# A change to a kernel

A Trainium2 kernel in raw Bass. Each change is traced through the code before it is run; then its result is given, and at the end why.

## The inputs

From the reference program:

~~~python
D_MODEL = 1024
BATCH = 1
SEQ = 1024
DEPTH = 2
N_META = 16
CHUNK = 64
META_PAD = CHUNK - N_META
D_MIX = D_MODEL
LRU_WIDTH = D_MIX // 2
LRU_HEADS = 8
LRU_HEAD_DIM = LRU_WIDTH // LRU_HEADS
LRU_C = 8.0
CONV_WIDTH = 4
CONV_LEFT = 2
CONV_RIGHT = CONV_WIDTH - 1 - CONV_LEFT
GLA_WIDTH = D_MIX - LRU_WIDTH
GLA_HEADS = 4
GLA_DV = GLA_WIDTH // GLA_HEADS
GLA_DK = GLA_DV // 2
GLA_RANK = 16
GLA_GATE_NORM = 16.0
D_FF = 4 * D_MODEL
EPS = 1e-6
IN_WIDTHS = [LRU_WIDTH, LRU_WIDTH,
             GLA_HEADS * GLA_DK, GLA_HEADS * GLA_DK,
             GLA_WIDTH, GLA_WIDTH,
             GLA_RANK, GLA_RANK]
D_IN = int(sum(IN_WIDTHS))
IN_SPLITS = [int(s) for s in np.cumsum(IN_WIDTHS)[:-1]]
kernel_name = "bidir_hymba_rglru_gla_block"
_drawn_inputs = setup_inputs
def setup_inputs(seed: int = 0) -> dict:
    key = jax.random.key(seed)
    ks = iter(jax.random.split(key, 40))
    nrm = lambda shape, scale: jax.random.normal(next(ks), shape, jnp.float32) * scale
    gain = lambda shape: 1.0 + nrm(shape, 0.05)
    def lam(shape):
        u = jax.random.uniform(next(ks), shape, jnp.float32, 0.9, 0.999)
        s = u ** (1.0 / LRU_C)
        return jnp.log(s) - jnp.log1p(-s)
    L = DEPTH
    return {
        "x": nrm((BATCH, SEQ, D_MODEL), 1.0),
        "meta_tokens": nrm((N_META, D_MODEL), 1.0),
        "norm_mix_pre": gain((L, D_MODEL)),
        "norm_mix_post": gain((L, D_MODEL)),
        "norm_mlp_pre": gain((L, D_MODEL)),
        "norm_mlp_post": gain((L, D_MODEL)),
        "w_in": nrm((L, D_MODEL, D_IN), D_MODEL ** -0.5),
        "conv_w": nrm((L, CONV_WIDTH, LRU_WIDTH), CONV_WIDTH ** -0.5),
        "conv_b": nrm((L, LRU_WIDTH), 0.01),
        "lru_wa_f": nrm((L, LRU_HEADS, LRU_HEAD_DIM, LRU_HEAD_DIM), LRU_HEAD_DIM ** -0.5),
        "lru_ba_f": nrm((L, LRU_WIDTH), 0.01),
        "lru_wx_f": nrm((L, LRU_HEADS, LRU_HEAD_DIM, LRU_HEAD_DIM), LRU_HEAD_DIM ** -0.5),
        "lru_bx_f": nrm((L, LRU_WIDTH), 0.01),
        "lru_lambda_f": lam((L, LRU_WIDTH)),
        "lru_wa_b": nrm((L, LRU_HEADS, LRU_HEAD_DIM, LRU_HEAD_DIM), LRU_HEAD_DIM ** -0.5),
        "lru_ba_b": nrm((L, LRU_WIDTH), 0.01),
        "lru_wx_b": nrm((L, LRU_HEADS, LRU_HEAD_DIM, LRU_HEAD_DIM), LRU_HEAD_DIM ** -0.5),
        "lru_bx_b": nrm((L, LRU_WIDTH), 0.01),
        "lru_lambda_b": lam((L, LRU_WIDTH)),
        "gla_wg_f": nrm((L, GLA_RANK, GLA_HEADS * GLA_DK), GLA_RANK ** -0.5),
        "gla_bg_f": nrm((L, GLA_HEADS * GLA_DK), 0.1),
        "gla_wg_b": nrm((L, GLA_RANK, GLA_HEADS * GLA_DK), GLA_RANK ** -0.5),
        "gla_bg_b": nrm((L, GLA_HEADS * GLA_DK), 0.1),
        "gla_head_norm": gain((L, GLA_WIDTH)),
        "w_out": nrm((L, D_MIX, D_MODEL), D_MIX ** -0.5),
        "w_mlp_up": nrm((L, D_MODEL, D_FF), D_MODEL ** -0.5),
        "w_mlp_down": nrm((L, D_FF, D_MODEL), D_FF ** -0.5),
    }
def setup_inputs(seed=0):
    import zlib
    import numpy as np
    out = dict(_drawn_inputs(seed))
    spreads = {}
    factors = {'lru_ba_f': 51.006,
     'lru_bx_f': 34.426,
     'lru_ba_b': 47.313,
     'lru_bx_b': 31.446,
     'gla_bg_f': 3.101,
     'gla_bg_b': 3.131}
    for name, (base, spread) in spreads.items():
        noise = np.random.default_rng([zlib.crc32(name.encode()), seed]).standard_normal(out[name].shape)
        drawn = base * np.exp(spread * noise) if base else spread * noise
        out[name] = __import__('jax').numpy.asarray(drawn.astype(out[name].dtype))
    for name, factor in factors.items():
        out[name] = (out[name] * factor).astype(out[name].dtype)
    return out
~~~

## The kernel

This version passes the check below. Parts that the changes do not touch are left out, as marked.

~~~python
import concourse.bass as bass
from concourse import mybir
from contextlib import ExitStack
from dataclasses import dataclass
L = 2
D = 1024
N_META, SEQ = 16, 1024
NT = N_META + SEQ
NB, BN = 3, 348
NP = NB * BN
KT = D // 128
LW, LT = 512, 4
# ... lines 13 to 15 left out
F_TILES, GROUPS, GT = 32, 8, 4
# ... lines 17 to 19 left out
U_OUT, U_MLP = 20, 28
UNITS = U_MLP + 8 * GROUPS
# ... lines 22 to 33 left out
J_O, J_MLP = 44, 52
NJ = J_MLP + 12 * GROUPS
SET_JOBS = ((NJ + 1) // 2, NJ // 2)
def u_x(t): return 3 * t
def u_gate(t): return 3 * t + 1
def u_v(t): return 3 * t + 2
U_Q, U_K, U_SG = 12, 14, 16
# ... lines 41 to 47 stand in the diff
FIRST = 3
X_PER = LT + HEADS + 2 * NX
ROW_PARTS = ((0, 4), (6, 4), (4, 2))
NR = HEADS * len(ROW_PARTS)
def squares_read(n):
    n -= SQ_RING
    n += n % QT == QT - 1
    return n + 1 - n // QT
@dataclass(frozen=True)
class Tokens:
    nb: int
    bn: int
    first: int
    n: int
    @property
    def pieces(self):
        return self.nb * QT
    def cols(self, b):
        return slice(b * self.bn, (b + 1) * self.bn)
    def used(self, b):
        return slice(b * self.bn, min((b + 1) * self.bn, self.n))
    def width(self, b):
        return min(self.bn, self.n - b * self.bn)
    def all(self):
# ... lines 72 to 92 stand in the diff
    f32, f32r, bf16, u8 = mybir.dt.float32, mybir.dt.float32r, mybir.dt.bfloat16, mybir.dt.uint8
    ALU, ACT = mybir.AluOpType, mybir.ActivationFunctionType
    h_mid = nc.dram_tensor("h_mid", (L, KT, 128, NP), f32, kind="Internal").ap()
    ctx = ExitStack()
    with ctx:
        def sb(name, shape, dt=f32):
            return ctx.enter_context(nc.sbuf_tensor(name, shape, dt))
        def sem(name):
            return ctx.enter_context(nc.semaphore(name))
# ... lines 102 to 105 left out
        ones = sb("ones", [128, 128])
# ... lines 107 to 123 left out
        acc = at("acc", [128, NP], A_ACC)
        T = [at("T0", [128, NP], A_T), at("T1", [128, NP], A_T + 1), at("T2", [128, NP], A_T + 2), at("T3", [128, NP], A_T3)]
# ... lines 126 to 155 left out
        Y = at("Y", [128, KT, NP], A_QK)
        act_hi = at("act_hi", [128, GT, NP], A_YL, f32r)
        act_lo = at("act_lo", [128, GT, NP], A_SG, f32r)
        assert 4 * 2 * 4 * 128 <= TB and 4 * NC * HEADS * DV <= 5 * TB and 4 * NC * 4 * DV <= 5 * TB
        wslots = (w_hl[:, 0], w_hl[:, 1], w_third, w_fourth, *w_out)
        banks = ctx.enter_context(nc.psum_tensor("banks", [128, 8, 512], f32))
# ... lines 162 to 170 left out
        def late_square(t, q):
            return late_sq[q % 2][:, t.cols(q // 2 % t.nb)]
        def sum_bank(l, norm, b):
            return banks[:, 6 + sum_index(l, norm, b) % 2, 0:of_norm(l, norm).bn]
        w_loaded = [sem(f"w_loaded{i}") for i in range(2)]
        w_rounded = sem("w_rounded")
        w_ready = sem("w_ready")
# ... lines 178 to 182 left out
        x_loaded = [sem(f"x_loaded{n}") for n in range(2 * NB)]
        mm_done = sem("mm_done")
        ps_free = [sem("ps_free_a"), sem("ps_free_b")]
# ... lines 186 to 206 left out
        sq_y, acc_done = sem("sq_y"), sem("acc_done")
        hold_loaded = [sem(f"hold_loaded{i}") for i in range(3)]
        block_done, block_free = sem("block_done"), sem("block_free")
        y_scaled, y_new = sem("y_scaled"), sem("y_new")
        h_stored = sem("h_stored")
        act_sq, a_hi, a_lo = sem("act_sq"), sem("a_hi"), sem("a_lo")
# ... lines 213 to 217 left out
        def done(l, j):
            return l * NJ + j + 1
        def freed(l, j):
            return l * SET_JOBS[j % 2] + j // 2 + 1
        block = ctx.enter_context(nc.Block())
        @block.sync
        def _(sp):
            sp.sem_inc(w_ready, 2)
            for s in (mm_done, *ps_free, ylru_done, lru_h, a_lo):
                sp.sem_inc(s, FIRST)
            sp.dma_start(par[:, :, 0:N_LOADED], params).then_inc(par_loaded, 16)
            sp.sem_inc(sum_read, 2)
            def pair(l, i):
                for s in range(2):
                    sp.wait_ge(w_ready, (l * PAIRS + i) * 2 + s + 1)
                    sp.dma_start(w_raw[:, s], w_units[l, i * 2 + s]).then_inc(w_loaded[s], 16)
            for l in range(L):
                pair(l, 0)
                if l > 0:
                    sp.wait_ge(mm_done, FIRST + done(l - 1, J_SG[0]))
# ... lines 238 to 248 left out
        def _(pool):
            nc.gpsimd.memset(ones[:, :], 1.0).then_inc(const_step, 1)
# ... lines 251 to 254 left out
            nc.gpsimd.memset(reset[:, 0:NT + 1:C], 0.0).then_inc(const_step, 1)
            nc.gpsimd.affine_select(out=ident[:, :], in_=ident[:, :], compare_op=ALU.not_equal, fill=1.0,
                                    base=0, pattern=[[-1, 128]], channel_multiplier=1).then_inc(const_step, 1)
            nc.gpsimd.memset(T[0][0:C, 0:C], 1.0).then_inc(const_step, 1)
# ... lines 259 to 265 left out
            def split(l, i, s, before, slot):
                unit = (l * PAIRS + i) * 2 + s
                pool.wait_ge(w_loaded[s], 16 * (l * PAIRS + i + 1))
                pool.wait_ge(mm_done, FIRST + before)
# ... lines 270 to 272 left out
                nc.gpsimd.tensor_tensor(slot[:, 1], w_raw[:, s], slot[:, 0].bitcast(f32), ALU.subtract).then_inc(w_ready, 1)
            def split_pair(l, i, before0, before1, slots=(0, 1)):
                for s, before in ((0, before0), (1, before1)):
                    split(l, i, s, before, wslots[slots[s]])
# ... lines 277 to 284 left out
            def split_gates(l, t):
                pool.wait_ge(gatew_loaded, 16 * (l * LT + t + 1))
                pool.wait_ge(mm_done, FIRST + (done(l, j_lru(t - 1, 3)) if t > 0 else l * NJ))
                pool.sem_inc(waited_pool, 1)
                nc.gpsimd.tensor_scalar(gates_hl[:, 0], gates_raw[:, :, :], 1.0, 1.0, ALU.mult, ALU.mult).then_inc(gates_hi, 1)
                pool.wait_ge(gates_hi, l * LT + t + 1)
                nc.gpsimd.tensor_tensor(gates_hl[:, 1], gates_raw[:, :, :], gates_hl[:, 0].bitcast(f32), ALU.subtract)\
                    .then_inc(gates_ready, 1)
# ... lines 293 to 299 stand in the diff
                pool.wait_ge(zgw_loaded, 16 * (l + 1))
                pool.sem_inc(waited_pool, 1)
                nc.gpsimd.tensor_scalar(zg_hl[:, :, 0], zg_raw[:, :, :], 1.0, 1.0, ALU.mult, ALU.mult).then_inc(zgw_step, 1)
# ... lines 303 to 328 left out
                split_pair(l, U_MLP // 2, done(l, J_O + 2), done(l, J_O + 3), (4, 5))
                split(l, U_MLP // 2 + 1, 0, done(l, J_O + 4), wslots[0])
                pool.wait_ge(x_lo, l * X_PER + NX + LT + HEADS + behind_mixer(l).pieces)
                split(l, U_MLP // 2 + 1, 1, done(l, J_O + 5), wslots[1])
                downs(l, 0, done(l, j_up(0, 2)), done(l, j_up(0, 3)))
                with pool.Fori(1, GROUPS - 1) as g:
                    ups(l, g)
# ... lines 336 to 343 stand in the diff
                for n, (wp, xp) in enumerate(((w[0], xs[0]), (w[0], xs[1]), (w[1], xs[0]))):
                    for b in range(t.nb):
                        ins = nc.tensor.matmul(out[:, b, 0:t.width(b)], wp, xp[:, t.used(b)],
                                               start=first and n == 0, stop=last and n == 2)
                return ins
            def wslot(s, k):
                return wslots[s][:, 0, k, :], wslots[s][:, 1, k, :]
            def xtile(k):
                return X[:, k, 0, :], X[:, k, 1, :]
            def take_set(l, j):
                pe.wait_ge(ps_free[j % 2], FIRST + l * SET_JOBS[j % 2] + j // 2)
            def unit_job(l, unit, s, jp, jx):
                pe.wait_ge(w_ready, l * UNITS + unit + 3)
                pe.wait_ge(ps_free[jp % 2], FIRST + l * SET_JOBS[jp % 2] + jx)
                t = behind_mixer(l)
                for k in range(KT):
                    ins = product(ps(jp, t=t), wslot(s, k), xtile(k), k == 0, k == KT - 1, t)
                ins.then_inc(mm_done, 1)
            def take_sum_bank(l, norm, b):
                pe.wait_ge(sum_read, sum_index(l, norm, b) + 1)
            def add_piece(l, norm, n, sbase):
                t, b, first, last = of_norm(l, norm), n // QT, n % QT == 0, n % QT == QT - 1
                if first:
                    take_sum_bank(l, norm, b)
                if sbase == 0:
                    pe.wait_ge(sq_added, n + 1)
                    nc.tensor.matmul(sum_bank(l, norm, b), ones[:, :], sq(t, n)[:, 0, :], start=first, stop=last)\
                        .then_inc(sum_done if last else sq_read, 1)
# ... lines 372 to 374 left out
                nc.tensor.matmul(sum_bank(l, norm, b), ones[:, :], sq(t, n)[:, 1, :], start=False, stop=last)\
                    .then_inc(sum_done if last else sq_read, 1)
            def first_pair(l, norm, unit, j, slots, xbase, sbase, last_sum):
# ... lines 378 to 385 left out
                for n in range(t.pieces):
                    m, b = piece(n)
                    late = b == t.nb - 1
                    lag = [k - QT for k in (m, m + 1) if k >= QT] if late else [m, m + 1]
                    if n == 0:
                        pe.wait_ge(w_ready, l * UNITS + unit + 3)
                        take_set(l, j)
                    pe.wait_ge(x_hi, xbase + n + 1)
                    for k in (m, m + 1):
                        hi_passes(0, b, k)
                    if n == 0:
                        pe.wait_ge(w_ready, l * UNITS + unit + 1 + 3)
# ... lines 398 to 401 left out
                    pe.wait_ge(x_lo, xbase + n + 1)
                    for k in (m, m + 1):
                        first = lo_pass(0, b, k)
                    if n == t.pieces - 1:
                        first.then_inc(mm_done, 1)
                    for k in lag:
                        lo_pass(1, b, k)
                    if n == (2 if t is FULL else 1) and last_sum:
                        row_sum(*last_sum)
                for k in range(QT, KT):
                    hi_passes(1, t.nb - 1, k)
                for k in range(QT, KT):
# ... lines 414 to 443 stand in the diff
                pe.wait_ge(xc_split, l * LT + t + 1)
                for n in range(4):
                    j = j_lru(t, n)
                    take_set(l, j)
                    product(ps(j), (gates_hl[:, 0, n, :], gates_hl[:, 1, n, :]), (xc_hl[:, 0, :], xc_hl[:, 1, :]), True, True)\
                        .then_inc(mm_done, 1)
            def decays(l, n):
                pe.wait_ge(decayw_loaded, 16 * (l + 1))
                pe.wait_ge(ps_free[J_ZG % 2], FIRST + freed(l, J_ZG))
# ... lines 453 to 456 left out
                ins.then_inc(mm_done, 1)
            def down_unit(l, g, i):
                s, t = i % 2, behind_mixer(l)
                pe.wait_ge(w_ready, l * UNITS + U_MLP + 8 * g + 4 + i + 3)
                order = ((0, (0, 1, 2)), (1, (0, 1)), (0, (3,)), (1, (2, 3))) if i == 0 else ((0, range(GT)), (1, range(GT)))
                for m, ks in order:
                    jp = j_down(0, 2 * i + m)
                    if ks[0] == 0:
                        pe.wait_ge(ps_free[jp % 2], FIRST + l * SET_JOBS[jp % 2] + 6 * g + jp // 2)
                    for k in ks:
                        if i == 0 and m == 0:
                            pe.wait_ge(a_hi, l * F_TILES + GT * g + k + 1)
                            pe.wait_ge(a_lo, FIRST + l * F_TILES + GT * g + k + 1)
                        ins = product(ps(jp, t=t), wslot(s, m * 4 + k), (act_hi[:, k, :], act_lo[:, k, :]),
                                      k == 0, k == GT - 1, t)
                    if ks[-1] == 3:
                        ins.then_inc(mm_done, 1)
            def chunk(c):
                return slice(c * C, (c + 1) * C)
            def to_rows(l, h, part):
                n = h * len(ROW_PARTS) + part
                if part == 0:
                    pe.wait_ge(ps_free[j_v(h) % 2], FIRST + freed(l, j_v(h)))
                if n >= 2:
                    pe.wait_ge(vtok_ready, l * NR + n - 1)
                first, count = ROW_PARTS[part]
# ... lines 483 to 485 left out
            def unit_with(l, unit, j, hooks):
                pe.wait_ge(w_ready, l * UNITS + unit + 3)
                take_set(l, j)
                for k in range(KT):
                    ins = product(ps(j), wslot(1 - unit % 2, k), xtile(k), k == 0, k == KT - 1)
                    if k == KT - 1:
                        ins.then_inc(mm_done, 1)
                    for work, args in hooks.get(k, ()):
                        work(l, *args)
            def gla(l, xbase):
# ... lines 496 to 560 left out
                def squares(c):
                    pe.wait_ge(osq_ready, l * NC + c + 1)
                    if c >= 1:
                        pe.wait_ge(ss_log, l * NC + c)
                    nc.tensor.matmul(banks[:, 3, 0:HEADS * C], ones[:, :], ki[:, :, chunk(c)], start=True, stop=True)\
                        .then_inc(g_ss, 1)
                def gate_part(h, k):
                    if k == 0:
                        pe.wait_ge(w_ready, l * UNITS + U_SG + h + 3)
                        take_set(l, J_SG[h])
                    ins = product(ps(J_SG[h]), wslot(1 - h % 2, k), xtile(k), k == 0, k == KT - 1)
                    if k == KT - 1:
                        ins.then_inc(mm_done, 1)
                def out_part(s, k):
                    pe.wait_ge(x_lo, xbase + NX + k + 1)
# ... lines 576 to 584 left out
                for c in range(NC):
# ... lines 586 to 591 left out
                    elif c == 7:
                        pe.wait_ge(w_ready, l * UNITS + U_OUT + 3)
# ... lines 594 to 601 left out
                pe.wait_ge(w_ready, l * UNITS + U_OUT + 1 + 3)
# ... lines 603 to 606 left out
                for k in range(LT, KT):
                    for s in range(2):
                        ins = out_part(s, k)
                        if k == KT - 1:
                            ins.then_inc(mm_done, 1)
            pe.wait_ge(const_ready, 1)
            pe.wait_ge(banks_zeroed, 2)
            for l in range(L):
                xbase = l * X_PER
# ... lines 616 to 623 left out
                ins.then_inc(mm_done, 1)
# ... lines 625 to 632 left out
                unit_with(l, U_Q, J_Q[0], {})
                decays(l, 3)
                unit_with(l, U_Q + 1, J_Q[1], {})
                rows = [(to_rows, (h, p)) for h in range(HEADS) for p in range(len(ROW_PARTS))]
# ... lines 637 to 645 stand in the diff
                for i in range(4):
                    down_unit(l, 0, i)
                with pe.Fori(1, GROUPS - 1) as g:
                    for i in range(GT):
                        unit_job(l, U_MLP + 8 * g + i, i % 2, J_MLP + i, (J_MLP + i) // 2 + 6 * g)
                    for i in range(4):
                        down_unit(l, g, i)
# ... lines 653 to 664 stand in the diff
                act.wait_ge(sum_done, sum_index(l, norm, b) + 1)
                nc.scalar.activation(rs[:, of_norm(l, norm).cols(b)], sum_bank(l, norm, b), ACT.Ln, scale=1.0 / D, bias=eps[:, 0:1])\
                    .then_inc(sum_read, 1)
            def inv_root(l, norm, b):
                act.wait_ge(sum_read, sum_index(l, norm, b) + 3)
                r = rs[:, of_norm(l, norm).cols(b)]
                nc.scalar.activation(r, r, ACT.Exp, scale=-0.5).then_inc(rs_ready, 1)
            def split_hi_and_square(l, gain, n, read, t):
# ... lines 673 to 679 left out
                nc.scalar.activation(sq(t, n), Y[:, m:m + 2, t.cols(b)], ACT.Square).then_inc(sq_h, 1)
            def last_sum(l, norm):
                log_mean(l, norm, of_norm(l, norm).nb - 1)
                inv_root(l, norm, of_norm(l, norm).nb - 1)
            def stream(dram, n, t):
                m, b = piece(n)
                return dram[m:m + 2, :, t.first + b * t.bn:t.first + (b + 1) * t.bn].rearrange("k p n -> p k n")
            def load_old(n, source, t):
                act.dma_start(h_old(t, n), stream(source, n, t)).then_inc(hold_loaded[n % 3], 16)
            def square_out(l, m, j, phase):
# ... lines 690 to 709 stand in the diff
                def root(norm, b):
                    log_mean(l, norm, b)
                    inv_root(l, norm, b)
                def new_piece(n):
                    m, b = piece(n)
                    act.wait_ge(y_new, total(pieces, l, phase) + n + 1)
                    if not last:
                        split_hi_and_square(l + phase, (P_GMLP, P_GMIX)[phase], n, (l * 2 + phase + 1) * NB * (QT - 1), t)
                    if n + 3 < t.pieces and not last:
                        load_old(n + 3, source, t)
# ... lines 720 to 734 stand in the diff
                    new_piece(3)
                    new_piece(4)
                    log_mean(l, norm + 1, 0)
                    new_piece(5)
                    new_piece(6)
                    inv_root(l, norm + 1, 0)
                    new_piece(7)
# ... lines 742 to 759 left out
            def load_x(n):
                tiles, c = slice(n % 2 * 4, n % 2 * 4 + 4), FULL.cols(n // 2)
                act.dma_start(Y[:, tiles, c], x_in[tiles, :, c].rearrange("k p n -> p k n")).then_inc(x_loaded[n], 16)
# ... lines 763 to 771 left out
            for n in range(NX):
                if n % 2 == 0:
                    act.wait_ge(x_loaded[n // 2], 16)
# ... lines 775 to 781 left out
            for l in range(L):
                xbase = l * X_PER + NX
                last_sum(l, PRE_MIX)
                nc.scalar.preload_act_table_set("sigmoid_and_others")
                for t in range(LT):
                    for n, (out, bias) in enumerate(((lr[:, 0], P_BAF), (li[:, 0], P_BXF), (lr[:, 1], P_BAB), (li[:, 1], P_BXB))):
                        j = j_lru(t, n)
                        if n == 0:
                            act.wait_ge(ylru_done, FIRST + l * LT + t)
                        act.wait_ge(mm_done, FIRST + done(l, j))
                        nc.scalar.activation(blk(out), ps(j), ACT.Sigmoid, bias=par[:, l, bias + t:bias + t + 1])\
                            .then_inc(ps_free[j % 2], 1)
                    for d in range(2):
                        act.wait_ge(ps_free[j_lru(t, 2 * d) % 2], FIRST + freed(l, j_lru(t, 2 * d)))
# ... lines 796 to 802 left out
                    for d in range(2):
                        act.wait_ge(lru_a, (l * LT + t) * 2 + d + 1)
                        nc.scalar.activation(lr[:, d, 0:NT], la[:, d, 0:NT], ACT.Square).then_inc(lru_a2, 1)
                    act.wait_ge(ps_free[j_gate(t) % 2], FIRST + freed(l, j_gate(t)))
                    nc.scalar.activation(gg[:, t, 0:NT], gg[:, t, 0:NT], ACT.Gelu_apprx_tanh).then_inc(gelu_done, 1)
                    for d in range(2):
                        act.wait_ge(lru_v, (l * LT + t) * 2 + d + 1)
                        nc.scalar.activation(lt_[:, d, 0:NT], lt_[:, d, 0:NT], ACT.Sqrt).then_inc(lru_root, 1)
# ... lines 811 to 838 left out
                act.wait_ge(ylru_done, FIRST + (l + 1) * LT)
# ... lines 840 to 850 left out
                def silu(h):
                    act.wait_ge(ps_free[J_SG[h] % 2], FIRST + freed(l, J_SG[h]))
                    nc.scalar.activation(sg[:, h, 0:NT], sg[:, h, 0:NT], ACT.Silu).then_inc(silu_done, 1)
                def scores_out(c):
                    bank = 4 if c == 0 else 6
                    act.wait_ge(g_s, l * NC + c + 1)
                    nc.scalar.activation(by_rows(ki[0:C, :, c * C:(c + 1) * C]),
                                         banks[0:C, bank:bank + 2, 0:2 * C].rearrange("p r (j c) -> p r j c", j=2), ACT.Copy).then_inc(p_fwd, 1)
# ... lines 859 to 870 left out
                def lru_hi(t):
                    if t == 0:
                        act.wait_ge(mm_done, FIRST + done(l, J_SG[3]))
                    nc.scalar.activation(X[:, t, 0, 0:out.n], gg[:, t, out.valid()], ACT.Copy).then_inc(x_hi, 1)
                def out_square(c):
                    act.wait_ge(g_o, l * NC + c + 1)
                    nc.scalar.activation(by_rows(ki[:, :, c * C:(c + 1) * C]),
                                         banks[:, 4:6, 0:2 * C].rearrange("p r (j c) -> p r j c", j=2), ACT.Square).then_inc(osq_ready, 1)
# ... lines 879 to 910 left out
                head_hi(3)
                act.wait_ge(x_lo, xbase + LT + HEADS)
                if l > 0:
# ... lines 914 to 920 stand in the diff
                def hidden(g, i):
                    jp, c = J_MLP + i, out.all()
                    act.wait_ge(ps_free[jp % 2], FIRST + l * SET_JOBS[jp % 2] + 6 * g + jp // 2 + 1)
                    if i >= 2:
                        act.wait_ge(a_lo, FIRST + l * F_TILES + g * GT + i - 1)
                    else:
                        act.wait_ge(a_lo, FIRST + l * F_TILES + g * GT)
                    nc.scalar.activation(T[2 + i % 2][:, c], T[i % 2][:, c], ACT.Square).then_inc(act_sq, 1)
                    act.wait_ge(act_sq, l * F_TILES + g * GT + i + 1)
                    nc.scalar.activation(act_hi[:, i, c], T[2 + i % 2][:, c], ACT.Copy).then_inc(a_hi, 1)
# ... lines 931 to 933 left out
                act.wait_ge(h_stored, 16 * (2 * NX * l + out.pieces))
                if l < L - 1:
                    for n in range(3):
                        load_old(n, h_mid[l], out)
                for i in range(GT):
                    hidden(GROUPS - 1, i)
                if l == L - 1:
                    for n in range(2 * out.nb):
# ... lines 942 to 950 stand in the diff
        @block.vector
        def _(dve):
            V = nc.vector
            def scaled_out(l, jp, jx, jd, out, rows=128, factor=None):
                dve.wait_ge(mm_done, FIRST + jd)
                if factor is None:
# ... lines 957 to 959 left out
                                                 op0=ALU.mult, op1=ALU.mult)
                ins.then_inc(ps_free[jp % 2], 1)
            def add_square(l, phase, m):
# ... lines 963 to 980 stand in the diff
                    ins = V.tensor_tensor(y, out, y, ALU.add) if add else V.tensor_copy(y, out)
                    ins.then_inc(ps_free[j % 2], 1)
# ... lines 983 to 989 stand in the diff
                else:
                    dve.wait_ge(mm_done, FIRST + done(l, j))
                y, out = Y[:, KT - late + u, t.cols(b)], banks[:, q % BANKS, 0:t.bn]
                ins = V.tensor_tensor(y, out, y, ALU.add) if add else V.tensor_copy(y, out)
                ins.then_inc(block_free if b < t.nb - 1 else ps_free[j % 2], 1)
            def add_halves(n):
                dve.wait_ge(sq_h, n + 1)
                s = sq(FULL, n)
                V.tensor_tensor(s[:, 0, :], s[:, 0, :], s[:, 1, :], ALU.add).then_inc(sq_added, 1)
            def split_lo(l, gain, n, xbase, t):
                m, b = piece(n)
                dve.wait_ge(x_hi, xbase + n + 1)
                for k in range(2):
                    ins = V.scalar_tensor_tensor(out=X[:, m + k, 1, t.cols(b)], in0=Y[:, m + k, t.cols(b)],
                                                 scalar=par[:, l, gain + m + k:gain + m + k + 1],
# ... lines 1005 to 1014 stand in the diff
                    y = Y[:, m:m + 2, c]
                    if m == 0:
                        dve.wait_ge(rs_ready, sum_index(l, POST_MIX + 2 * phase, b) + 1)
# ... lines 1018 to 1024 stand in the diff
                        old = h_old(t, n)
                    for k in range(2):
# ... lines 1027 to 1033 stand in the diff
                        block_out(l, phase, b, u, add)
# ... lines 1035 to 1040 stand in the diff
                out(0, range(1, late))
# ... lines 1042 to 1054 stand in the diff
                    new_piece(2)
                    out(2, second)
                    sums(2, first)
                    new_piece(3)
                    sums(2, second)
                    for n in range(4, NX):
                        new_piece(n)
                if not last:
                    split_lo(*next_gain, t.pieces - 1, xbase, t)
            for b in (NB - 1, 2 * NB - 1):
                V.memset(banks[:, b, FULL.width(NB - 1):BN], 0.0).then_inc(banks_zeroed, 1)
# ... lines 1066 to 1097 left out
            for l in range(L):
                xbase = l * X_PER + NX
                def root_in(t):
                    for d in range(2):
                        n = (l * LT + t) * 2 + d
                        dve.wait_ge(lru_root, n + 1)
                        V.tensor_tensor(li[:, d, 0:NT], li[:, d, 0:NT], lt_[:, d, 0:NT], ALU.mult).then_inc(lru_u, 1)
                def scans(t):
                    for d in range(2):
# ... lines 1107 to 1112 left out
                        V.tensor_tensor_scan(h, a, u, 0.0, ALU.mult, ALU.add).then_inc(lru_h, 1)
                def lru_result(t):
                    dve.wait_ge(lru_h, FIRST + (l * LT + t) * 2 + 2)
                    V.tensor_tensor(lr[:, 0, 0:NT], lr[:, 0, 0:NT], lr[:, 1, 0:NT], ALU.add).then_inc(lru_sum, 1)
                    dve.wait_ge(lru_sum, l * LT + t + 1)
                    dve.wait_ge(gelu_done, l * LT + t + 1)
                    V.tensor_tensor(gg[:, t, 0:NT], lr[:, 0, 0:NT], gg[:, t, 0:NT], ALU.mult).then_inc(ylru_done, 1)
                def branch_in(t):
                    scaled_out(l, j_x(t), 0, done(l, j_x(t)), blk(xb[:, 2:2 + NP]))
                    dve.wait_ge(ps_free[j_x(t) % 2], FIRST + freed(l, j_x(t)))
                    V.memset(xb[:, 2 + NT:2 + NP], 0.0).then_inc(branch_end, 1)
# ... lines 1124 to 1404 left out
~~~

## The check

Each version is built for the chip and then run in the instruction-level simulator with its race detector on. The run must end, and the outputs must be finite and agree with the reference within bounds. A version can fail by a data race, a semaphore race, a deadlock, NaN or inf, wrong values, a read of memory that it has not written, or a refusal by the build. The simulator fills memory that was never written with NaN and refuses most reads of bytes that still belong to an earlier tile.

## Change 1, to the kernel above

~~~diff
--- before.py
+++ after.py
@@ -41,7 +41,7 @@
 def j_up(g, i): return J_MLP + 12 * g + i
 def j_down(g, m): return J_MLP + 12 * g + GT + m
 PRE_MIX, POST_MIX, PRE_MLP, POST_MLP, NEXT_PRE_MIX = range(5)
-LATE = (2, 4)
+LATE = ((2, 4), (3, KT))
 BANKS = 2 * NB
 NX, QT = NB * KT // 2, KT // 2
 SQ_RING = 3
@@ -72,21 +72,30 @@
         return slice(0, self.nb * self.bn)
     def valid(self):
         return slice(self.first, self.first + self.n)
-FULL, LAST = Tokens(NB, BN, 0, NT), Tokens(2, 512, N_META, SEQ)
+FULL, LAST, TAIL = Tokens(NB, BN, 0, NT), Tokens(2, 512, N_META, SEQ), Tokens(4, 256, N_META, SEQ)
 def behind_mixer(l):
     return LAST if l == L - 1 else FULL
+def projected_tokens(l, phase):
+    return TAIL if (l, phase) == (L - 1, 1) else behind_mixer(l)
 def of_norm(l, norm):
-    return FULL if norm in (PRE_MIX, NEXT_PRE_MIX) else behind_mixer(l)
+    if norm in (PRE_MIX, NEXT_PRE_MIX):
+        return FULL
+    return projected_tokens(l, 1) if norm == POST_MLP else behind_mixer(l)
 def total(per_phase, l, phase):
-    return sum(per_phase(behind_mixer(i // 2), i % 2) for i in range(2 * l + phase))
-def adds(t, phase): return KT - LATE[phase] - 1 + t.nb * LATE[phase]
-def squares(t, phase): return KT - LATE[phase] + t.nb * LATE[phase]
-def blocks(t, phase): return (t.nb - 1) * LATE[phase]
-def pieces(t, phase): return t.pieces
+    return sum(per_phase(i // 2, i % 2) for i in range(2 * l + phase))
+def whole(l, phase): return KT - LATE[l][phase]
+def whole_adds(l, phase): return max(whole(l, phase) - 1, 0)
+def per_block(l, phase): return LATE[l][phase] - (whole(l, phase) == 0)
+def adds(l, phase): return whole_adds(l, phase) + projected_tokens(l, phase).nb * per_block(l, phase)
+def squares(l, phase): return whole(l, phase) + projected_tokens(l, phase).nb * LATE[l][phase]
+def blocks(l, phase): return (projected_tokens(l, phase).nb - 1) * LATE[l][phase]
+def pieces(l, phase): return projected_tokens(l, phase).pieces
+def ring_place(l, phase, b, u):
+    return b * per_block(l, phase) + u - (whole(l, phase) == 0)
 def sum_index(l, norm, b):
     return l * 4 * NB + sum(of_norm(l, n).nb for n in range(norm)) + b
-def j_late(phase):
-    return J_O + KT - LATE[0] if phase == 0 else j_down(GROUPS - 1, KT - LATE[1])
+def j_late(l, phase):
+    return J_O + whole(l, 0) if phase == 0 else j_down(GROUPS - 1, whole(l, 1))
 def piece(n):
     return n % QT * 2, n // QT
 def trunk_kernel(nc, x_in, w_units, w_zg, w_gates, w_decay, params, h_out):
@@ -293,7 +302,7 @@
             for l in range(L):
                 if l > 0:
                     split(l, 0, 0, done(l - 1, j_down(GROUPS - 1, 1)), wslots[0])
-                    pool.wait_ge(acc_done, total(adds, l - 1, 1) + KT - 1)
+                    pool.wait_ge(acc_done, total(adds, l - 1, 1) + whole_adds(l - 1, 1) + LATE[l - 1][1])
                     split(l, 0, 1, done(l - 1, j_down(GROUPS - 1, 3)), wslots[1])
                 else:
                     split_pair(l, 0, 0, 0)
@@ -336,8 +345,12 @@
                     downs(l, g, done(l, j_up(g, 2)), done(l, j_up(g, 3)))
                 g = GROUPS - 1
                 ups(l, g)
-                split_pair(l, U_MLP // 2 + 4 * g + 2, done(l, j_up(g, 2)), done(l, j_up(g, 3)))
-                split_pair(l, U_MLP // 2 + 4 * g + 3, done(l, J_O + 6), done(l, J_O + 7), (2, 3))
+                if l < L - 1:
+                    split_pair(l, U_MLP // 2 + 4 * g + 2, done(l, j_up(g, 2)), done(l, j_up(g, 3)))
+                    split_pair(l, U_MLP // 2 + 4 * g + 3, done(l, J_O + 6), done(l, J_O + 7), (2, 3))
+                else:
+                    split_pair(l, U_MLP // 2 + 4 * g + 2, done(l, J_O + 6), done(l, J_O + 7), (2, 3))
+                    split_pair(l, U_MLP // 2 + 4 * g + 3, done(l, j_up(g, 2)), done(l, j_up(g, 3)))
         @block.tensor
         def _(pe):
             def product(out, w, xs, first, last, t=FULL):
@@ -414,30 +427,45 @@
                     ins = lo_pass(1, t.nb - 1, k)
                 ins.then_inc(mm_done, 1)
             def by_blocks(l, phase, units, slots, xs, sums):
-                t, late, j0, first_block = behind_mixer(l), LATE[phase], j_late(phase), total(blocks, l, phase)
-                per_unit = late // len(units)
+                t, late, j0, first_block = projected_tokens(l, phase), LATE[l][phase], j_late(l, phase), total(blocks, l, phase)
+                per_unit, last_k = late // len(units), len(xs) - 1
+                def job(b, u, ks):
+                    q = b * late + u
+                    if ks[0] == 0:
+                        if q in (0, NB):
+                            take_set(l, j0 + (j0 % 2 != q // NB))
+                        before = q - BANKS
+                        if before >= 0 and before // late < t.nb - 1:
+                            pe.wait_ge(block_free, first_block + before + 1)
+                        elif before >= 0:
+                            j = j0 + before % late
+                            pe.wait_ge(ps_free[j % 2], FIRST + freed(l, j))
+                        if b == 0 and u % per_unit == 0:
+                            pe.wait_ge(w_ready, l * UNITS + units[u // per_unit] + 3)
+                    for i in ks:
+                        if (b, u, i) in sums:
+                            row_sum(l, phase, sums[b, u, i])
+                        if late == KT and (b, u) == (0, 0):
+                            pe.wait_ge(a_hi, l * F_TILES + GT * (GROUPS - 1) + i + 1)
+                            pe.wait_ge(a_lo, FIRST + l * F_TILES + GT * (GROUPS - 1) + i + 1)
+                        x, w = xs[i], wslot(slots[u // per_unit], u % per_unit * len(xs) + i)
+                        for n, (wp, xp) in enumerate(((w[0], x[0]), (w[0], x[1]), (w[1], x[0]))):
+                            ins = nc.tensor.matmul(banks[:, q % BANKS, 0:t.width(b)], wp, xp[:, t.used(b)],
+                                                   start=i == 0 and n == 0, stop=i == last_k and n == 2)
+                    if ks[-1] == last_k:
+                        ins.then_inc(block_done if b < t.nb - 1 else mm_done, 1)
                 for b in range(t.nb):
                     for u in range(late):
-                        q = b * late + u
-                        if q % NB == 0 and q < BANKS:
-                            take_set(l, j0 + q // NB)
-                        if q >= BANKS:
-                            pe.wait_ge(block_free, first_block + q - BANKS + 1)
-                        if b == 0 and u % per_unit == 0:
-                            pe.wait_ge(w_ready, l * UNITS + units[u // per_unit] + 3)
-                        for i, x in enumerate(xs):
-                            if (b, u, i) in sums:
-                                row_sum(l, phase, sums[b, u, i])
-                            w = wslot(slots[u // per_unit], u % per_unit * len(xs) + i)
-                            for n, (wp, xp) in enumerate(((w[0], x[0]), (w[0], x[1]), (w[1], x[0]))):
-                                ins = nc.tensor.matmul(banks[:, q % BANKS, 0:t.width(b)], wp, xp[:, t.used(b)],
-                                                       start=i == 0 and n == 0, stop=i == len(xs) - 1 and n == 2)
-                        ins.then_inc(block_done if b < t.nb - 1 else mm_done, 1)
+                        if late == KT and b == 0 and u < 4:
+                            for v, ks in [(v, ks) for ks in ((0, 1, 2), (3,)) for v in range(4)] if u == 0 else ():
+                                job(b, v, ks)
+                        else:
+                            job(b, u, range(len(xs)))
             def row_sum(l, phase, b):
                 norm = POST_MIX + 2 * phase
                 take_sum_bank(l, norm, b)
-                pe.wait_ge(acc_done, total(adds, l, phase) + KT - LATE[phase] - 1 + (b + 1) * LATE[phase])
-                nc.tensor.matmul(sum_bank(l, norm, b), ones[:, :], acc[:, behind_mixer(l).cols(b)], start=True, stop=True)\
+                pe.wait_ge(acc_done, total(adds, l, phase) + whole_adds(l, phase) + (b + 1) * per_block(l, phase))
+                nc.tensor.matmul(sum_bank(l, norm, b), ones[:, :], acc[:, projected_tokens(l, phase).cols(b)], start=True, stop=True)\
                     .then_inc(sum_done, 1)
             def lru_gates(l, t):
                 pe.wait_ge(gates_ready, l * LT + t + 1)
@@ -637,9 +665,11 @@
                 unit_with(l, U_K, J_K[0], {3 + n: [rows[n]] for n in range(5)})
                 unit_with(l, U_K + 1, J_K[1], {n: [rows[5 + n]] for n in range(7)})
                 gla(l, xbase)
-                for m, s in ((2, 4), (3, 5), (4, 0), (5, 1)):
-                    unit_job(l, U_OUT + m, s, J_O + m, (J_O + m) // 2)
-                by_blocks(l, 0, (U_OUT + 6, U_OUT + 7), (2, 3), [xtile(k) for k in range(KT)], {(1, 0, 5): 0, (2, 1, 6): 1})
+                out_slots = (1, 0, 4, 5, 0, 1, 2, 3)
+                for m in range(2, whole(l, 0)):
+                    unit_job(l, U_OUT + m, out_slots[m], J_O + m, (J_O + m) // 2)
+                by_blocks(l, 0, range(U_OUT + whole(l, 0), U_OUT + KT), out_slots[whole(l, 0):], [xtile(k) for k in range(KT)],
+                          {(1, 0, 5): 0, (2, 1, 6): 1})
                 first_pair(l, PRE_MLP, U_MLP, J_MLP, (4, 5), xbase + NX + LT + HEADS, l * 2 * NX + NX, (l, 0, behind_mixer(l).nb - 1))
                 unit_job(l, U_MLP + 2, 0, J_MLP + 2, (J_MLP + 2) // 2)
                 unit_job(l, U_MLP + 3, 1, J_MLP + 3, (J_MLP + 3) // 2)
@@ -653,12 +683,14 @@
                 g = GROUPS - 1
                 for i in range(GT):
                     unit_job(l, U_MLP + 8 * g + i, i % 2, j_up(g, i), j_up(g, i) // 2)
-                for i in range(2):
+                for i in range(whole(l, 1) // 2):
                     down_unit(l, g, i)
-                by_blocks(l, 1, (U_MLP + 8 * g + 6, U_MLP + 8 * g + 7), (2, 3), [(act_hi[:, k, :], act_lo[:, k, :]) for k in range(GT)],
-                          {(1, 1, 2): 0, (2, 3, 2): 1})
+                first = whole(l, 1) // 2
+                by_blocks(l, 1, range(U_MLP + 8 * g + GT + first, U_MLP + 8 * g + 2 * GT), (0, 1, 2, 3)[first:] if l < L - 1 else (2, 3, 0, 1),
+                          [(act_hi[:, k, :], act_lo[:, k, :]) for k in range(GT)],
+                          {(1, 1, 2): 0, (2, 3, 2): 1} if l < L - 1 else {(b, 1, 0): b - 1 for b in range(1, TAIL.nb)})
                 if l == L - 1:
-                    row_sum(l, 1, behind_mixer(l).nb - 1)
+                    row_sum(l, 1, TAIL.nb - 1)
         @block.scalar
         def _(act):
             def log_mean(l, norm, b):
@@ -690,20 +722,23 @@
                 act.wait_ge(ps_free[j % 2], FIRST + l * SET_JOBS[j % 2] + j // 2 + 1)
                 if m >= 3:
                     act.wait_ge(acc_done, total(adds, l, phase) + m - 2)
-                out, c = acc if m == 0 else T[2 + m % 2], behind_mixer(l).all()
+                out, c = acc if m == 0 else T[2 + m % 2], projected_tokens(l, phase).all()
                 nc.scalar.activation(out[:, c], Y[:, m, c], ACT.Square).then_inc(sq_y, 1)
             def square_block(l, phase, b, u):
-                t, late, j = behind_mixer(l), LATE[phase], j_late(phase) + u
-                q = b * late + u
+                t, late, j = projected_tokens(l, phase), LATE[l][phase], j_late(l, phase) + u
+                p = ring_place(l, phase, b, u)
                 if b < t.nb - 1:
-                    act.wait_ge(block_free, total(blocks, l, phase) + q + 1)
+                    act.wait_ge(block_free, total(blocks, l, phase) + b * late + u + 1)
                 else:
                     act.wait_ge(ps_free[j % 2], FIRST + l * SET_JOBS[j % 2] + j // 2 + 1)
-                if q >= 2 * t.nb:
-                    act.wait_ge(acc_done, total(adds, l, phase) + KT - late - 1 + q - 2 * t.nb + 1)
-                nc.scalar.activation(late_square(t, q), Y[:, KT - late + u, t.cols(b)], ACT.Square).then_inc(sq_y, 1)
+                straight = u == 0 and whole(l, phase) == 0
+                if p >= 2 * t.nb and not straight:
+                    act.wait_ge(acc_done, total(adds, l, phase) + whole_adds(l, phase) + p - 2 * t.nb + 1)
+                out = acc[:, t.cols(b)] if straight else late_square(t, p)
+                nc.scalar.activation(out, Y[:, KT - late + u, t.cols(b)], ACT.Square).then_inc(sq_y, 1)
             def update(l, phase, source, target):
-                t, late, norm, last = behind_mixer(l), LATE[phase], POST_MIX + 2 * phase, (l, phase) == (L - 1, 1)
+                t, late, norm = projected_tokens(l, phase), LATE[l][phase], POST_MIX + 2 * phase
+                last = t is TAIL
                 def squares_of(b, us):
                     for u in us:
                         square_block(l, phase, b, u)
@@ -720,15 +755,23 @@
                     act.dma_start(stream(target, n, t), Y[:, m:m + 2, t.cols(b)]).then_inc(h_stored, 16)
                 first, second = range(late // 2), range(late // 2, late)
                 squares_of(0, range(late))
+                if last:
+                    for b in range(1, t.nb):
+                        for u in range(late):
+                            square_block(l, phase, b, u)
+                            if u == 1:
+                                root(norm, b - 1)
+                            if u % 2 == 1 and (b, u) > (1, 1):
+                                new_piece((b - 1) * QT + u // 2 - 1)
+                    root(norm, t.nb - 1)
+                    for n in range(t.pieces - QT - 1, t.pieces):
+                        new_piece(n)
+                    return
                 root(norm, 0)
                 squares_of(1, first)
                 new_piece(0)
                 squares_of(1, second)
-                if last:
-                    root(norm, 1)
-                    for n in range(1, t.pieces):
-                        new_piece(n)
-                elif t is LAST:
+                if t is LAST:
                     new_piece(1)
                     new_piece(2)
                     root(norm, 1)
@@ -914,7 +957,7 @@
                     act.wait_ge(h_stored, 16 * 2 * NX * l)
                 for n in range(3):
                     load_old(n, h_out[l - 1] if l > 0 else x_in, out)
-                for m in range(KT - LATE[0]):
+                for m in range(whole(l, 0)):
                     square_out(l, m, J_O + m, 0)
                 update(l, 0, h_out[l - 1] if l > 0 else x_in, h_mid[l])
                 last_sum(l, PRE_MLP)
@@ -942,9 +985,8 @@
                         tiles, first = slice(n % 2 * 4, n % 2 * 4 + 4), out.first + n // 2 * out.bn
                         act.dma_start(X[:, tiles, 0, out.cols(n // 2)].bitcast(f32), h_mid[l, tiles, :, first:first + out.bn].rearrange("k p n -> p k n"))\
                             .then_inc(x_loaded[n], 16)
-                for m in range(KT - LATE[1]):
-                    if m < 2:
-                        act.wait_ge(a_lo, FIRST + (l + 1) * F_TILES)
+                act.wait_ge(a_lo, FIRST + (l + 1) * F_TILES)
+                for m in range(whole(l, 1)):
                     square_out(l, m, j_down(GROUPS - 1, m), 1)
                 update(l, 1, h_mid[l], h_out[l])
             act.wait_ge(h_stored, 16 * total(pieces, L, 0))
@@ -963,18 +1005,18 @@
                 dve.wait_ge(sq_y, total(squares, l, phase) + m + 1)
                 if m >= 2:
                     dve.wait_ge(acc_done, total(adds, l, phase) + m - 1)
-                c = behind_mixer(l).all()
+                c = projected_tokens(l, phase).all()
                 V.tensor_tensor(acc[:, c], acc[:, c], T[2 + m % 2][:, c], ALU.add).then_inc(acc_done, 1)
             def add_block(l, phase, b, u):
-                late = LATE[phase]
-                q = b * late + u
-                dve.wait_ge(sq_y, total(squares, l, phase) + KT - late + q + 1)
-                dve.wait_ge(acc_done, total(adds, l, phase) + KT - late - 1 + q)
-                a, t = acc[:, behind_mixer(l).cols(b)], behind_mixer(l)
-                V.tensor_tensor(a, a, late_square(t, q), ALU.add).then_inc(acc_done, 1)
+                t, late, p = projected_tokens(l, phase), LATE[l][phase], ring_place(l, phase, b, u)
+                dve.wait_ge(sq_y, total(squares, l, phase) + whole(l, phase) + b * late + u + 1)
+                if whole_adds(l, phase) + p > 0:
+                    dve.wait_ge(acc_done, total(adds, l, phase) + whole_adds(l, phase) + p)
+                a = acc[:, t.cols(b)]
+                V.tensor_tensor(a, a, late_square(t, p), ALU.add).then_inc(acc_done, 1)
             def projected(l, phase, j0, add):
                 t = behind_mixer(l)
-                for m in range(KT - LATE[phase]):
+                for m in range(whole(l, phase)):
                     j = j0 + m
                     dve.wait_ge(mm_done, FIRST + done(l, j))
                     y, out = blk(Y[:, m, :], t), ps(j, t=t)
@@ -983,7 +1025,7 @@
                     if m >= 2:
                         add_square(l, phase, m - 1)
             def block_out(l, phase, b, u, add):
-                t, late, j = behind_mixer(l), LATE[phase], j_late(phase) + u
+                t, late, j = projected_tokens(l, phase), LATE[l][phase], j_late(l, phase) + u
                 q = b * late + u
                 if b < t.nb - 1:
                     dve.wait_ge(block_done, total(blocks, l, phase) + q + 1)
@@ -1005,10 +1047,10 @@
                                                  in1=X[:, m + k, 0, t.cols(b)].bitcast(f32), op0=ALU.mult, op1=ALU.subtract)
                 ins.then_inc(x_lo, 1)
             def update(l, phase, gain):
-                t, done_before, late, add = behind_mixer(l), total(pieces, l, phase), LATE[phase], phase == 1
+                t, done_before, late, add = projected_tokens(l, phase), total(pieces, l, phase), LATE[l][phase], phase == 1
                 xbase = l * X_PER + NX + LT + HEADS if phase == 0 else (l + 1) * X_PER
                 next_gain = (l + phase, (P_GMLP, P_GMIX)[phase])
-                last = (l, phase) == (L - 1, 1)
+                last = t is TAIL
                 def new_piece(n):
                     m, b = piece(n)
                     c = t.cols(b)
@@ -1018,7 +1060,7 @@
                     V.tensor_tensor(y, y, rs[:, c].unsqueeze(1).to_broadcast([128, 2, t.bn]), ALU.mult).then_inc(y_scaled, 1)
                     dve.wait_ge(y_scaled, done_before + n + 1)
                     if last:
-                        dve.wait_ge(x_loaded[n // 2], 32)
+                        dve.wait_ge(x_loaded[b * t.bn // LAST.bn * 2 + m // 4], 32)
                         old = X[:, m:m + 2, 0, c].bitcast(f32)
                     else:
                         dve.wait_ge(hold_loaded[n % 3], 16 * ((l * 2 + phase) * (NX // 3) + n // 3 + 1))
@@ -1027,7 +1069,7 @@
                         ins = V.scalar_tensor_tensor(out=y[:, k], in0=y[:, k], scalar=par[:, l, gain + m + k:gain + m + k + 1],
                                                      in1=old[:, k], op0=ALU.mult, op1=ALU.add)
                     ins.then_inc(y_new, 1)
-                    if n >= 1 and not last:
+                    if n >= (1 if t is FULL else 2) and not last:
                         split_lo(*next_gain, n - 1, xbase, t)
                 def out(b, us):
                     for u in us:
@@ -1035,6 +1077,18 @@
                 def sums(b, us):
                     for u in us:
                         add_block(l, phase, b, u)
+                if last:
+                    for b in range(t.nb):
+                        for u in range(late):
+                            block_out(l, phase, b, u, add)
+                            if u >= 2:
+                                add_block(l, phase, b, u - 1)
+                            if b > 0 and u % 2 == 1:
+                                new_piece((b - 1) * QT + u // 2)
+                        add_block(l, phase, b, late - 1)
+                    for n in range(t.pieces - QT, t.pieces):
+                        new_piece(n)
+                    return
                 first, second = range(late // 2), range(late // 2, late)
                 out(0, range(1))
                 add_square(l, phase, KT - late - 1)
@@ -1042,13 +1096,18 @@
                 sums(0, range(late))
                 out(1, first)
                 new_piece(0)
-                out(1, second)
-                sums(1, first)
                 if t is LAST:
-                    sums(1, second)
-                    for n in range(1, t.pieces):
+                    out(1, range(1, 2))
+                    split_lo(*next_gain, 0, xbase, t)
+                    sums(1, range(1))
+                    new_piece(1)
+                    out(1, range(2, 3))
+                    sums(1, range(1, 3))
+                    for n in range(2, t.pieces):
                         new_piece(n)
                 else:
+                    out(1, second)
+                    sums(1, first)
                     new_piece(1)
                     sums(1, second)
                     out(2, first)
~~~

### Trace

1. The diff, in order.
 - `LATE` becomes per layer: (2,4) for layer 0, (3,8) for layer 1.
 - `TAIL` = 4 blocks of 256 is used for (L-1, phase 1). `of_norm`, `total`, the counters and `ring_place` follow it.
 - Pool: the wait before the next layer's split is rewritten, and the order of the last group's down splits is swapped for the last layer.
 - PE: `by_blocks` is built on `job(b,u,ks)`. `row_sum`, the out slots and the last group's down units change.
 - ACT: `square_out`, `square_block`, `update` and the `a_lo` wait.
 - DVE: `add_square`, `add_block`, `projected`, `block_out`, `update`, and `split_lo` lag 2 for LAST.

2. Counters. Layer 0, phase 0: whole 6, whole_adds 5, per_block 2, adds 5+6=11; the old value was 8-2-1+6=11. Layer 0, phase 1: whole 4, adds 3+12=15, as before. Layer 1, phase 0: whole 5, adds 4+2·3=10, squares 5+6=11, blocks 3. Layer 1, phase 1: whole 0, whole_adds 0, per_block 7, adds 28, squares 32, blocks 24, pieces 16. The pool wait for l=1 is total + 3 + 4 = 7, and the old one was KT-1 = 7. Equal.

3. PSUM banks in layer 1, phase 1. `j_late` = j_down(7,0) = 52+84+4 = 140, even. q=0 takes set 140 (even) and q=3 takes set 141. Banks 0..5 follow q%6. Widths are 256, starting at column 0 of each bank. For q≥6, `before`=q-6, and before//8 < 3 up to before=23 (q=29), which waits `block_free` first_block+before+1. q=30 and 31 have before 24 and 25, in block 3. These wait `ps_free[j%2]` ≥ FIRST+freed(l, 140 or 141). The DVE block_out of b=3 increments ps_free for u=0 (j=140) and u=1 (j=141). They match one to one.

4. ps_free counts in the last block. Jobs 140..147 each increment once: four per parity, and the earlier 140 jobs of the layer increment as before. `take_set(141)` waits for the j=139 release. The order of these releases on DVE is unchanged. Good.

5. Layer 1, phase 0: `j_late`=44+5=49, odd. q=0: j0 + (1 != 0) = 50, so set 50 (even) owns banks 0..2. q=3: 49 + (1 != 1) = 49, odd, banks 3..5. `take_set(50)` waits FIRST + l·SET + 25, meaning 25 even releases, jobs 0..48. `take_set(49)` waits 24 odd releases, jobs 1..47. Both are available from earlier jobs. LAST has nb 2, so q runs 0..5 and there is no reuse. Bank width is 512: `banks[:, q % BANKS, 0:t.bn]` fits. The releases of block 1 are q=3,4,5, j=49,50,51: banks 3,4,5 all lie in the odd set. Block 0 (q=0,1,2) uses block_free instead.

6. Can a later job reuse a bank early after this? Next is J_MLP=52 (even set, banks 0..2), which takes 26 even releases, the last being j=50. j=50 is b=1,u=1, released after block 0 is read by in-order DVE, so banks 0..2 have been read. J 53 (odd) needs 26 odd releases, through j=51, which is bank 5's read, the last. `first_pair` for LAST takes both sets in lines partly left out. The set-to-bank mapping `ps(j)` is also left out; banks b and NB+b are implied by `take_set(j0+q//NB)` and by the `banks_zeroed` banks 2 and 5.

7. Does square_block of ACT wait properly in layer 1, phase 0? For b=1 it waits ps_free[j%2] ≥ FIRST+l·SET+j//2+1: j=49 → 25 odd releases, j=50 → 26 even, j=51 → 26 odd. DVE completes in order, so each is exact.

8. The `late_square` ring has 2·nb places: `late_sq[q % 2][:, cols(q//2 % nb)]`. Layer 1, phase 0: p=0..5, with p≥4 waiting adds 4+p-4+1, the add of p-4. Correct. The Y row is 8-3+u = 5..7 and whole is 0..4. In phase 1, p=b·7+u-1 and the ring has 8 places: 256-wide blocks over four column ranges = 1024 ≤ NP 1044. p≥8 waits whole_adds 0 + p-7, the add of p-8. Correct. For u=0, p=b·7-1 is unused because it is straight.

9. Straight write of `acc[:, cols(b)]`: at phase start, who still reads acc? The previous reader is layer 1, phase 0's row_sum of both blocks on PE, long past through sum_done and the MLP chain; `square_block` waits block_free of this phase, and PE is in order. Closed. Does acc overlap late_sq or T? The places of late_sq are left out; ACT hidden reads T, and the added `a_lo` wait of (l+1)·F_TILES covers the last hidden's T use.

10. add_block(b,u≥1): it waits sq_y ≥ total+b·8+u+1, so the square of (b,u) and, by ACT order, the straight one are covered. acc_done waits for p. For u=1,b=0, p=0 gives no wait; the preceding writer is ACT's straight square, covered by sq_y. total(squares)=11+(4+12)+11, consistent with the ACT increments.

11. DVE loop of last: block_out u=0..7, add_block(u-1) for u≥2, then add 7: adds 1..7 = seven. For b>0, new_piece at u=1,3,5,7 gives pieces (b-1)·4+0..3. At (b,u=1) the piece needs rs_ready for block b-1, which ACT computes at root(b-1) after square_block(b,1). That square needs block_free of (b,1), issued before new_piece on DVE. Good. Root needs sum_done from row_sum(b-1), placed in PE at (b,1,0), before job (b,1). It needs acc_done (b)·7, all adds of block b-1, done before (b,0). PE job (b,1) requires bank q-6 free, done. No cycle. For block 1, square p = 7+u-1: u=2, p=8 waits for the add of p=0. Fine.

12. Does ACT deadlock on new_piece((b-1)·4+u//2-1)? At b=1,u=3 it is new_piece(0), produced at DVE (1,1). At b=2,u=1 it is excluded only for (1,1), so it is new_piece(4+0-1=3), produced at (1,7). After the loop the count runs to (3,7): 8+3-1=10; the tail is range(16-5=11, 16). Complete. y_new ≥ total+n+1 has total(pieces, 1, 1)=12+12+8=32, matching DVE.

13. x_loaded index: b·256//512·2 + m//4, giving b=0,1→0/1 and b=2,3→2/3. The ACT loads are `range(2*out.nb)`=4 with LAST columns at X[..., 0, 512·k]. TAIL.cols(b) are the same columns. Value 32: x_loaded received 16 at start. X's last PE reader is a J_MLP job of group 7, guarded by the `ps_free` wait in `hidden`, whose DVE release is in left-out lines.

14. X is overwritten while DVE still reads? split_lo for layer 1 phase 0 precedes the MLP. The new lag: LAST pieces 0..7; split_lo(0) explicit after `out(1, range(1,2))`, then new_piece(n≥2) splits n-1: 1..6, then final 7. Each once. add_block coverage: sums(1) 0, then 1,2. Order for late=3: first=range(1), second=range(1,3). `out(1, first)` is u=0, then 1, then 2. PE row_sum in this phase is {(1,0,5):0}, needing whole_adds+3=7 adds: `sums(0)` precedes out(1). Good. split_lo(0) waits x_hi, which ACT issues after new_piece(0), following squares_of(1, range(1)); no wait on later DVE work. ACT then does squares_of(1,{1,2}), needing p=4,5 adds of p 0,1. Fine, then new_piece(1),(2), root(1). new_piece(2) on ACT needs DVE new_piece(2), which follows sums(1, …) and split_lo(1), needing x_hi 2 from ACT new_piece(1). DVE new_piece(2) is block 0 (m=4). Good; DVE sums need squares already issued. Row_sum 1 comes in first_pair at n==1: it follows piece x_lo 2, from split_lo(1), produced inside DVE new_piece(2). Root(1) needs only that. Fine.

15. Phase 0 out slots: units 2..4 use slots 4,5,0 and units 5,6,7 use 1,2,3; the old ones are the same. per_unit=3//3=1, index i over 8 k's. By_blocks waits w_ready for U_OUT+5 at b=0. Pool frees slot 1 before U_MLP+3 by `done(l, J_O+5)`=49, slot 0 by J_O+4, and slots 2 and 3 by J_O+6 and J_O+7. J_O+5 now completes in block 1 rather than as a unit. Pool waits on mm_done: block-0 jobs increment block_done, the last block mm_done, so job 49's value appears when q=3 ends and slot 1 is then done. Good. Order: pool first waits for J_O+4, then x_lo ≥ pieces, then slot 1. PE in first_pair needs units U_MLP and +1 in slots 4 and 5, loaded earlier. Good.

16. Last group swap: first raw pair (units 4,5) goes to slots 2,3 after J_O+6/7, and units 6,7 to slots 0,1 after j_up 2/3 of g. PE uses slots (2,3,0,1), per_unit=2. Who used slots 2,3 last? `downs` is left out; `down_unit` uses wslot(i%2), so groups 0..6 use 0 and 1 and ups use i%2 too, except group 0's first two in slots 4 and 5. Slots 0,1 are last read by j_up(g,2), j_up(g,3). Deadlock check: none of these waits on phase 1's by_blocks. Slots 2,3 may alias A_T-like storage (`w_third`, `w_fourth`); layer 0 writes them at the same guard, but slightly later in the stream, after j_up(g,3) through unit order. Their placement lines are left out. Now they are written as soon as units 4,5 load, after `ups(l, g)`, whose own waits include earlier groups' downs.

17. First block order in job: ks (0,1,2) for v 0..3, then (3,). v=3 has q=3, take_set(141). v=0..3 use banks 0..3 with four open groups, each in a separate bank, so start flags do not collide. a_hi waits are for (0,0) only; i=3 waits at (0,0,3), before v=1..3 use k=3. Weight wait at u=2 (unit 1 of units) sits at ks[0]==0. `mm_done` for prior jobs: take_set(140) waits ps_free of j=138, j_up(7,2), drained by DVE. DVE and hidden reads do not depend on by_blocks. ki, range indices and `units` slicing are sound.

18. Y accumulation: projected(l,1,…) has zero whole units for group 7, so every Y row is added by block_out, row 0+u, width 256 at TAIL.cols: 0..1023. In DVE `update`, the `last` branch returns before `add_square(KT-late-1)`. ACT load of rs uses of_norm(POST_MLP)=TAIL; sum_index is 12+3+2+2+b, and the take_sum_bank parity alternates. `sum_index(NEXT_PRE_MIX)` for l=0 is 3+3+3+3=12=4·NB, intact.

19. inv_root waits sum_read ≥ index+3: initial 2 plus index+1 logs. With log then root per block it holds. take_sum_bank(b) needs index+1 reads, the log of index-2. Fine.

20. The riskiest change is the reused banks in TAIL's last block and the early writes to slots 2 and 3. The first is closed by the `block_free` waits and `pe.wait_ge(ps_free[j % 2], ...)`, and the second by `done(l, J_O + 6)` and `done(l, J_O + 7)` as far as is printed. No printed line yields a fault, so the forecast is a pass, with residual doubt over the left-out aliasing.

Verdict before the run: it passes the check (chance of passing: 77 in 100).

### Result

The version passed the check. It also gave the right result on a Trainium2 chip.

## Why change 1 passed

A near version failed with a data race:

~~~text
RaceCondition: Single-core race (core 0)
READ(act_hi_95) without proper synchronization with prior op WRITE(act_hi_95) which is Activation instruction #699, but this READ is only synchronized with Activation instructions through #697.
Prior Instruction I-11255 : ACT Activation wait:S[act_sq]>=63 out=[dt.float32r@act_hi_95_set+2088:[[4176, 128], [1, 1024]]] in=[dt.float32@T2_53_set:[[1044, 128], [1, 1024]], 0, 1, 0] func=ActivationFunctionType.Copy  update:S[a_hi]++1
[cut]
~~~

From that version to this one:

~~~diff
--- before.py
+++ after.py
@@ -346,6 +346,10 @@
                 g = GROUPS - 1
                 ups(l, g)
-                split_pair(l, U_MLP // 2 + 4 * g + 2, done(l, j_up(g, 2)), done(l, j_up(g, 3)))
-                split_pair(l, U_MLP // 2 + 4 * g + 3, done(l, J_O + 6), done(l, J_O + 7), (2, 3))
+                if l < L - 1:
+                    split_pair(l, U_MLP // 2 + 4 * g + 2, done(l, j_up(g, 2)), done(l, j_up(g, 3)))
+                    split_pair(l, U_MLP // 2 + 4 * g + 3, done(l, J_O + 6), done(l, J_O + 7), (2, 3))
+                else:
+                    split_pair(l, U_MLP // 2 + 4 * g + 2, done(l, J_O + 6), done(l, J_O + 7), (2, 3))
+                    split_pair(l, U_MLP // 2 + 4 * g + 3, done(l, j_up(g, 2)), done(l, j_up(g, 3)))
         @block.tensor
         def _(pe):
@@ -454,6 +458,5 @@
                     for u in range(late):
                         if late == KT and b == 0 and u < 4:
-                            for v, ks in (((0, (0, 1)), (1, (0, 1)), (2, (0, 1, 2)), (0, (2,)), (1, (2,)), (0, (3,)), (1, (3,)),
-                                           (2, (3,)), (3, range(GT))) if u == 0 else ()):
+                            for v, ks in [(v, ks) for ks in ((0, 1, 2), (3,)) for v in range(4)] if u == 0 else ():
                                 job(b, v, ks)
                         else:
@@ -684,5 +687,5 @@
                     down_unit(l, g, i)
                 first = whole(l, 1) // 2
-                by_blocks(l, 1, range(U_MLP + 8 * g + GT + first, U_MLP + 8 * g + 2 * GT), (0, 1, 2, 3)[first:],
+                by_blocks(l, 1, range(U_MLP + 8 * g + GT + first, U_MLP + 8 * g + 2 * GT), (0, 1, 2, 3)[first:] if l < L - 1 else (2, 3, 0, 1),
                           [(act_hi[:, k, :], act_lo[:, k, :]) for k in range(GT)],
                           {(1, 1, 2): 0, (2, 3, 2): 1} if l < L - 1 else {(b, 1, 0): b - 1 for b in range(1, TAIL.nb)})
~~~

The easiest place to break is the interleaved first block of `by_blocks` in the last layer. Only `if late == KT and (b, u) == (0, 0):` waits on `a_hi` and `a_lo`. Jobs (0,1), (0,2) and (0,3) read the same `act_hi` and `act_lo` tiles with no wait of their own, so job (0,0) must reach each k first.

The new list, `for ks in ((0, 1, 2), (3,)) for v in range(4)`, runs v=0 first in both rounds. For k=2 it waits for `a_hi` ≥ 32+28+2+1 = 63 and `a_lo` ≥ FIRST+63 = 66 before any other job reads that tile.

The near version ran `(2, (0, 1, 2))` before `(0, (2,))`. Its message names a WRITE at offset 2088 = 2·1044, which is k=2, issued after `act_sq` ≥ 63. The READ was ordered only through #697, likely the k=1 copy. The message does not print the reader; it is likely the job (0,2) matmul. The deciding rule comes from the code and the message: a wait covers later reads on the same queue, not earlier ones. The changed slots and split order are not tied to this message.

The trace in hindsight. The forecast was right. Step 17 came nearest to the deciding point: it saw that the waits belong to (0,0) only. But it walked just k=3 ("before v=1..3 use k=3") and left k=0..2 unstated, and step 20 ranked other places as riskiest.

False words:
- Step 1, "`split_lo` lag 2 for LAST": the lag stays 1 (`n - 1`); only its start moves to n ≥ 2, as step 14 shows.
- Step 10, "total(squares)=11+(4+12)+11": layer 0, phase 0 gives 6+6=12, so the total is 12+16+11=39.
- Step 11, "That square needs block_free of (b,1)": this holds for b=1 and 2; for b=3, the last block, `square_block` waits on `ps_free`.
- Step 14, "which follows sums(1, …) and split_lo(1)": DVE `new_piece(2)` runs `split_lo(1)` at its end, after it has raised `y_new`, so ACT's `new_piece(2)` does not wait for that split.
- Step 15, "`done(l, J_O+5)`=49": 49 is the job; `done(1, 49)` is 148+50=198.

Steps 6, 9, 13 and 16 rested partly on left-out lines. The passing runs found no fault from the aliasing of slots 2 and 3 or of `late_sq`.

To carry over. When a change interleaves matmul jobs and only one job carries the producer waits, list the issue order for each k and check that the waiting job reaches every tile before any other job reads it.
